# A change to a kernel

A Trainium2 kernel in raw Bass. Each change is traced through the code before it is run; then its result is given, and at the end why.

## The inputs

From the reference program:

~~~python
D_MODEL = 1024
BATCH = 1
SEQ = 128
DEPTH = 2
DEC_BATCH = 1
DEC_SEQ = 256
PAST_LEN = 128
GRID_W = 64
N_MIXERS = 2
N_MLSTM_LAYERS = (DEPTH + 1) // 2
N_ATTN_LAYERS = DEPTH // 2
EPS = 1e-6
M_HEADS = 4
M_DQK = D_MODEL // (2 * M_HEADS)
M_DV = D_MODEL // M_HEADS
M_CHUNK = 128
M_CONV_W = 3
M_QK_DIM = 2 * M_HEADS * M_DQK
M_V_DIM = M_HEADS * M_DV
M_IN_DIM = M_QK_DIM + M_V_DIM + M_V_DIM + 4 * M_HEADS
M_F_BIAS_LO = 3.0
M_F_BIAS_HI = 6.0
A_HEADS = 16
A_KV_HEADS = 4
A_HEAD_DIM = D_MODEL // A_HEADS
A_ROPE_AXIS = A_HEAD_DIM // 2
ROPE_THETA = 10000.0
Q_BLOCK = 128
A_QKV_DIM = (A_HEADS + 2 * A_KV_HEADS) * A_HEAD_DIM
P_HEADS = 8
P_NKEYS = 128
P_NEXPERTS = P_NKEYS * P_NKEYS
P_DKEY = 256
P_TOPK = 16
P_TOKEN_BLOCK = 128
kernel_name = 'hybrid_mlstm_gqa_peer_diffusion_step'
~~~

The reference program's inputs, by name, type and shape:

~~~text
x_prompt: float32 [1, 128, 1024]
x_sample: float32 [1, 256, 1024]
state_mlstm_C: float32 [1, 1, 2, 4, 128, 256]
state_mlstm_n: float32 [1, 1, 2, 4, 128]
state_mlstm_m: float32 [1, 1, 2, 4]
cache_attn_k: float32 [1, 1, 4, 128, 64]
cache_attn_v: float32 [1, 1, 4, 128, 64]
c: float32 [1, 1024]
c_ctx: float32 [1024]
ada_w: float32 [2, 1024, 6144]
ada_b: float32 [2, 6144]
norm_g: float32 [2, 2, 1024]
final_g: float32 [1024]
mlstm_w_in: float32 [1, 1024, 3088]
mlstm_conv_w: float32 [1, 3, 1024]
mlstm_conv_b: float32 [1, 1024]
mlstm_gate_b: float32 [1, 16]
mlstm_head_g: float32 [1, 1024]
mlstm_w_out: float32 [1, 1024, 1024]
attn_w_qkv: float32 [1, 1024, 1536]
attn_q_g: float32 [1, 64]
attn_k_g: float32 [1, 64]
attn_w_out: float32 [1, 1024, 1024]
peer_w_q: float32 [2, 1024, 2048]
peer_subkeys: float32 [2, 8, 2, 128, 128]
peer_u: float32 [2, 16384, 1024]
peer_v: float32 [2, 16384, 1024]
~~~

## The kernel

This version passes the check below. Parts that the changes do not touch are left out, as marked.

~~~python
import concourse.bass as bass
from concourse import mybir
from contextlib import ExitStack
import numpy as np
F32 = mybir.dt.float32
U32 = mybir.dt.uint32
ALU = mybir.AluOpType
ACT = mybir.ActivationFunctionType
AX = mybir.AxisListType
P = 128
D = 1024
KC = D // P
EPS = 1e-6
DEPTH = 2
MH, DQK, DV = 4, 128, 256
KSCALE = DQK ** -0.5
AH, AKV, HD = 16, 4, 64
ASCALE = HD ** -0.5
QKV = (AH + 2 * AKV) * HD
PH, NKEYS, TOPK = 8, 128, 16
NSETS = 2 * PH
EXPERTS = NKEYS * NKEYS
SLOTS = PH * TOPK
GS = 2
GROUPS = SLOTS // GS
QUARTERS = 4
QH = PH // QUARTERS
RING = 6
WC = 256
WRING = 3
BANKS = 6
NEG = -1.0e30
SIDE_PLACES = [(0, 1, 3, 4, 5), (1, 3, 5), (1, 3, 5), (0, 1, 3, 4, 5), (1, 3, 5), (1, 3, 5)]
BLOCKS = {"P": [0], "S": [1, 2]}
COND = [0, 1, 1]
# ... lines 36 to 42 left out
NSMALL = _at
def plan():
    def norm(l, w, g):
        for b in BLOCKS[g]:
            yield ("NORM", l, w, b)
            yield ("NT", l, w, b)
    def mlstm(g):
        nb = len(BLOCKS[g])
        yield from norm(0, 0, g)
        yield from (("MLQK", g, h) for h in range(2))
        for h in range(2):
            yield ("CONV", g, h)
            yield ("MLV", g, h)
        yield ("MLG", g)
        for d in range(2):
            order = list(range(nb))[::1 - 2 * d]
            for n, b in enumerate(order):
                yield ("MLA", g, d, b)
                yield ("MLB", g, d, b)
                if g == "P" or n < nb - 1:
                    yield ("MLC", g, d, b)
        yield ("MLN", g)
        yield from (("MLO", g, h) for h in range(2))
        yield ("T2", 0, g)
        yield from (("OUT", 0, g, h) for h in range(2))
    def attention(g):
        nb = len(BLOCKS[g])
        yield from norm(1, 0, g)
        yield from (("AQKV", g, h) for h in range(3))
        if g == "S":
            yield ("AC", g)
        yield from (("AN", g, b) for b in range(nb))
        yield from (("AT", g, b) for b in range(nb))
        yield from (("AS", g, b, kv) for b in range(nb) for kv in range(AKV))
        yield ("T2", 1, g)
        yield from (("OUT", 1, g, h) for h in range(2))
    def choice(l, g, b, quarters, queries):
        for q in quarters:
            if queries:
                yield ("PQ", l, g, q)
            yield from ((k, l, g, b, q) for k in ("PS", "PT", "PC", "PG"))
    def cost(s):
        both = "S" in s
        return {"MLQK": 13, "MLV": 13, "MLO": 13, "OUT": 13, "PQ": 13, "AQKV": 13, "AS": 11, "MOD": 10}.get(s[0], 0) / (2 - both) \
            or {"MLA": 8, "MLG": 8, "MLN": 10, "PS": 4, "PC": 5, "PG": 7, "PT": 5, "AN": 12, "CONV": 6, "NT": 4}.get(s[0], 6)
    def spread(l, b, steps):
        steps = list(steps)
        total = sum(cost(s) for s in steps)
        done = spent = 0
        chosen = QUARTERS - sum(s[0] == "PG" and (s[1], BLOCKS[s[2]][s[3]]) == (l, b) for s in steps)
        for s in steps:
            upto = min(int((GROUPS - 4) * spent / total), chosen * GROUPS // QUARTERS)
            if upto > done:
                yield ("GROUPS", l, b, done, upto)
                done = upto
            yield s
            spent += cost(s)
            chosen += s[0] == "PG" and (s[1], BLOCKS[s[2]][s[3]]) == (l, b)
        yield ("GATE", l, b)
        yield ("GROUPS", l, b, done, GROUPS)
        yield ("FIN", l, b)
    yield ("INIT",)
    yield from (("MOD", 0, q) for q in range(2))
    context = list(mlstm("P"))
    for s in context:
        if s == ("MLB", "P", 0, 0):
            yield ("MOD", 0, 2)
        if s == ("MLC", "P", 0, 0):
            yield ("MOD", 0, 3)
        if s == ("MLB", "P", 1, 0):
            yield ("MOD", 0, 4)
        if s == ("MLC", "P", 1, 0):
            yield ("MOD", 0, 5)
        yield s
    yield from norm(0, 1, "P")
    for q in range(QUARTERS):
        yield ("PQ", 0, "P", q)
        yield ("PS", 0, "P", 0, q)
        if q == 0:
            yield from ((k, 0, "P", 0, 0) for k in ("PT", "PC", "PG"))
    rest = [(k, 0, "P", 0, q) for q in range(1, QUARTERS) for k in ("PT", "PC", "PG")]
    first, others, every = range(1), range(1, QUARTERS), range(QUARTERS)
    yield from spread(0, 0, [*rest, *mlstm("S"), *norm(0, 1, "S"), *choice(0, "S", 0, first, True)])
    yield from spread(0, 1, [*choice(0, "S", 0, others, True), *choice(0, "S", 1, every, False),
                             *(("MOD", 1, q) for q in range(6))])
    yield from spread(0, 2, [*attention("P"), *norm(1, 1, "P"), *choice(1, "P", 0, every, True)])
    yield from spread(1, 0, [*attention("S"), *norm(1, 1, "S"), *choice(1, "S", 0, first, True)])
    yield from spread(1, 1, [*choice(1, "S", 0, others, True), *choice(1, "S", 1, every, False), ("FG",), ("YOUT", 0)])
    yield from spread(1, 2, [("YOUT", 1)])
    yield ("YOUT", 2)
PLAN = list(plan())
def in_order(who):
    late = {"P": (), "A": ("NT", "MLQK", "MLV", "MLO", "AQKV", "PQ", "OUT", "T2", "PS"),
            "D": ("NT", "MLQK", "MLV", "MLO", "AQKV", "PQ", "OUT", "T2", "PS", "MOD")}[who]
    order, i = [], 0
    while i < len(PLAN):
        if PLAN[i][0] in late and PLAN[i + 1][0] == "GROUPS":
            order += [i + 1, i]
            i += 2
        else:
            order.append(i)
            i += 1
    return order
def psum_tiles(s):
    k = s[0]
    nb = len(BLOCKS[s[1]]) if len(s) > 1 and s[1] in ("P", "S") else 0
    if k == "MOD":
        return "AADADADD"
    if k == "NT":
        return "AD"
    if k == "MLQK":
        return "AAAA"
    if k in ("MLV", "MLO", "AQKV"):
        return "A" * (2 * nb)
    if k == "MLG":
        return "DD"
    if k == "MLA":
        return "DDA"
    if k == "MLB":
        return "AD" * MH if s[1] == "S" else "D" * MH
    if k == "MLC":
        return "D" * (1 + MH)
    if k == "T2":
        return "A" * (2 * len(BLOCKS[s[2]]) + 2)
    if k == "OUT":
        return "D" * (2 * len(BLOCKS[s[2]]))
    if k == "PQ":
        return "AAAA"
    if k == "PS":
        return "D" if s[4] else "DAA"
    if k == "AC":
        return "A"
    if k == "AT":
        return "AAA"
    if k == "AS":
        return "AAAADDDDD"
    if k in ("GATE", "FG"):
        return "AA"
    return ""
MOD_ROWS, MOD_COLUMNS = (0, 1, 3, 5), (2, 4, 6, 7)
def weight_tiles(s, A):
    k = s[0]
    def cols(w, first, n, per):
        w = w.rearrange("(k p) n -> p k n", p=P)
        return [(w[:, :, (first + j) * WC:(first + j + 1) * WC], per * (j + 1) - 1) for j in range(n)]
    if k == "MOD":
        w = A["ada_w"][s[1]].rearrange("(p k) n -> p k n", p=P)
        return [(w[:, :, (4 * s[2] + j) * WC:(4 * s[2] + j + 1) * WC], MOD_ROWS[j]) for j in range(4)]
    if k == "MLQK":
        return cols(A["mlstm_w_in"][0], 2 * s[2], 2, 2)
    if k == "MLV":
        return cols(A["mlstm_w_in"][0], 4 + 2 * s[2], 2, len(BLOCKS[s[1]]))
    if k == "MLO":
        return cols(A["mlstm_w_in"][0], 8 + 2 * s[2], 2, len(BLOCKS[s[1]]))
    if k == "AQKV":
        return cols(A["attn_w_qkv"][0], 2 * s[2], 2, len(BLOCKS[s[1]]))
    if k == "OUT":
        w = A["mlstm_w_out"] if s[1] == 0 else A["attn_w_out"]
        return cols(w[0], 2 * s[3], 2, len(BLOCKS[s[2]]))
    if k == "PQ":
        return cols(A["peer_w_q"][s[1]], 2 * s[3], 2, 2)
    if k == "PS":
        n = 2 * QH * NKEYS
        return [(A["subkeys"][s[1], :, s[4] * n:(s[4] + 1) * n], 0)]
    return []
def weight_loads(A):
    loads, turns, free_at, tiles = [], {}, {}, 0
    early = True
    for s in PLAN:
        for src, last in weight_tiles(s, A):
            n = len(loads)
            place = n % (WRING + RING * GS) if early else n % WRING
            turns[place] = turns.get(place, 0) + 1
            loads.append((src, place, turns[place], free_at.get(place, 0)))
            free_at[place] = tiles + last + 1
        tiles += len(psum_tiles(s))
        early = early and s[0] != "PS"
    return loads
ACT_ENDS = ("INIT", "CONV")
IDLE = {"P": ("INIT", "NORM", "CONV", "MLN", "PT", "PC", "PG", "AN", "FIN", "YOUT"), "A": ("PT", "PC", "OUT", "FIN"),
        "D": ("INIT", "MLQK", "PQ", "AQKV", "T2", "AC", "GATE", "FG")}
def dve_ends(s):
    return s[0] in ("MLV", "MLG", "MLB", "MLN", "MLO", "OUT", "PT", "PC", "PG", "AN", "FIN", "YOUT", "NORM") \
        or (s[0] == "MOD" and s[2] in (1, 4))
def needed(i, who):
    s = PLAN[i]
    def after(*kinds):
        return max(j for j in range(i) if PLAN[j][0] in kinds) + 1
    if s[0] in ("MLQK", "MLV", "MLG", "PQ", "AQKV"):
        return after("NT")
    if s[0] == "MOD":
        return after("INIT")
    if s[0] == "MLO" and who == "P":
        return after("NT")
    if s[0] == "OUT" and who == "P":
        return after("T2")
    if s[0] == "PS" and who != "D":
        return after("PQ")
    if s[0] == "AS" and who == "P":
        return after("AT")
    return i
def has_side(order, ring):
    return ring in SIDE_PLACES[order]
def side_sums(n):
    return sum(has_side(g // GROUPS, g % RING) for g in range(n))
def trunk(nc, A, O):
    ctx = ExitStack()
    with ctx:
        def sb(name, shape, dt=F32):
            return ctx.enter_context(nc.sbuf_tensor(name, shape, dt))
        def sem(name):
            return ctx.enter_context(nc.semaphore(name))
        rows = sb("rows", [P, RING * GS, 2 * D])
        wt = sb("wt", [P, WRING, KC * WC])
        x = sb("x", [P, 3, D])
        xb = sb("xb", [P, 2, D])
        hT = sb("hT", [P, KC, 2 * P])
        small = sb("small", [P, NSMALL])
        diag = sb("diag", [P, RING * GS, P])
        eidx = sb("eidx", [P, 3, SLOTS], U32)
        gate = sb("gate", [P, 3, SLOTS])
        act_in = sb("act_in", [P, RING, GS])
        act_out = sb("act_out", [P, RING, GS])
        wv = sb("wv", [P, RING, GS])
        cs = sb("cs", [P, KC, 32])
        side = sb("side", [P, D])
        modT = sb("modT", [P, DEPTH, 48, 2])
        gain = sb("gain", [P, DEPTH, 2, KC, 2])
        mod_rows = sb("mod_rows", [P, 2, WC])
        st = sb("st", [P, 256])
        ARENA = 8220
        arena = sb("arena", [P, ARENA])
        def cst(name):
            a, n = SMALL[name]
            return small[:, a:a + n]
# ... lines 278 to 284 left out
        def area(at, *shape):
            n = 1
            for v in shape:
                n *= v
            assert at + n <= ARENA, (at, shape)
            a = arena[:, at:at + n]
            if len(shape) == 2:
                a = a.rearrange("p (a b) -> p a b", b=shape[1])
            if len(shape) == 3:
                a = a.rearrange("p (a b c) -> p a b c", b=shape[1], c=shape[2])
            return a, at + n
# ... lines 296 to 302 left out
        W = xn[:, 0:512].rearrange("p (h n) -> p h n", n=P)
        WT = xn[:, 512:1024].rearrange("p (h n) -> p h n", n=P)
        Nn = sb("Nn", [P, MH, DV + 1])
        Nflat = Nn[:].rearrange("p a b -> p (a b)")
        gbc = Nflat[:, 0:D]
        final_gain = hT[:].rearrange("p a b -> p (a b)")[:, 0:D]
        qkv, at = area(D, 2, QKV)
        qTa, at = area(at, AH // 2, 2 * P)
        kTa, at = area(at, AKV, 3 * P)
        kdup, at = area(at, AKV, 2, HD)
        vc = xn[:, 3 * 2 * P:D].rearrange("p (v n) -> p v n", n=HD)
        sq20 = area(D + 2 * QKV, 20 * HD)[0]
        prA = [hT[:].rearrange("p a b -> p (a b)")[:, i * 3 * P:(i + 1) * 3 * P] for i in range(4)]
        pTa = [xn[:, i * 3 * P:(i + 1) * 3 * P] for i in range(2)]
        qTp, at = area(D, NSETS, 2 * P)
        sc, at = area(at, NSETS, NKEYS)
        cand, at = area(at, PH // 2, TOPK * TOPK)
        top1 = Nflat[:, 0:256].rearrange("p (s k) -> p s k", k=TOPK)
        i1f = Nflat[:, 256:512].rearrange("p (s k) -> p s k", k=TOPK)
        topc = Nflat[:, 512:640].rearrange("p (s k) -> p s k", k=TOPK)
        pij = Nflat[:, 640:896].rearrange("p (a s) -> p a s", a=2)
        i1u = xn[:, 0:256].bitcast(U32).rearrange("p (s k) -> p s k", k=TOPK)
        posu = xn[:, 256:384].bitcast(U32).rearrange("p (s k) -> p s k", k=TOPK)
        piju = xn[:, 384:640].bitcast(U32).rearrange("p (a s) -> p a s", a=2)
        e12 = xn[:, 640:896].rearrange("p (a s) -> p a s", a=2)
        def cols(a, n):
            return st[:, a:a + n]
        ssq, ms, sd, rstd = (cols(i * 20, 20) for i in range(4))
        ig = cols(80, 16).rearrange("p (b d h) -> p b d h", b=2, d=2)
        nlf = cols(96, 16).rearrange("p (b d h) -> p b d h", b=2, d=2)
        bt = cols(112, 32).rearrange("p (b n) -> p b n", b=2)
        rcol = cols(144, 16).rearrange("p (b d h) -> p b d h", b=2, d=2)
        mst = cols(160, 8).rearrange("p (d h) -> p d h", d=2)
        rall, rmx, nMp = cols(168, 4), cols(172, 4), cols(176, 4)
        t12, ae = cols(180, 8), cols(188, 8)
        dww, dw = cols(196, 8), cols(204, 8)
        den, rden = cols(212, 4), cols(216, 4)
        mpp = cols(220, 4)
        smx, nsmx, rsum, rrs = cols(224, 4), cols(228, 4), cols(232, 4), cols(236, 4)
        gsum, grec = cols(240, 8), cols(248, 8)
        gtmp = xn[:, 0:128].rearrange("p (a n) -> p a n", a=4)
        gates_all = gtmp[:, 0].rearrange("p (b n) -> p b n", b=2)
        acc = ctx.enter_context(nc.psum_tensor("acc", [P, D], F32))
        banks = [ctx.enter_context(nc.psum_tensor(f"bank{i}", [P, 512], F32)) for i in range(BANKS)]
        inputs_in = sem("inputs_in")
        w_in = [sem(f"weights_in{i}") for i in range(WRING + RING * GS)]
        loads = weight_loads(A)
        rows_in = [sem(f"rows_in{i}") for i in range(RING * GS)]
        tile_full = sem("tile_full")
        act_freed, dve_freed = sem("act_emptied_tile"), sem("dve_emptied_tile")
        freed = {"A": act_freed, "D": dve_freed}
        act_step, dve_step = sem("act_step"), sem("dve_step")
        act_chain, dve_chain = sem("act_chain"), sem("dve_chain")
        zeroed = sem("zeroed")
        squares, mean_sq, root = sem("squares"), sem("mean_sq"), sem("root")
        convolved, abs_gate, soft_gate, log_gate = sem("convolved"), sem("abs_gate"), sem("soft_gate"), sem("log_gate")
        decay_rows, maxima, probs_raw = sem("decay_rows"), sem("maxima"), sem("probs_raw")
        carry_in, carry_exp, state_in, state_out = sem("carry_in"), sem("carry_exp"), sem("state_in"), sem("state_out")
        key_pairs, cache_in, row_max, kv_done = sem("key_pairs"), sem("cache_in"), sem("row_max"), sem("kv_done")
        tops, top_exp, experts_chosen = sem("tops"), sem("top_exp"), sem("experts_chosen")
        dots, gelus, weighted, diags, summed = sem("dots"), sem("gelus"), sem("weighted"), sem("diags"), sem("summed")
        side_summed, side_zero = sem("side_summed"), sem("side_zero")
        sum_read, y_done, stored = sem("sum_read"), sem("y_done"), sem("stored")
        def places(who):
            owner, seen = [], {}
            place = {"first": 0, "chain": 0}
            before = []
            total = {"A": 0, "D": 0, "acts": 0, "dves": 0}
            for s in PLAN:
                before.append((len(owner), total["A"], total["D"], total["acts"], total["dves"]))
                for e in psum_tiles(s):
                    total[e] += 1
                    owner.append((e, total[e]))
                total["acts"] += s[0] in ACT_ENDS
                total["dves"] += dve_ends(s)
            def begin(i):
                place["first"] = before[i][0]
                return (0, 0, 0, 0, 0) if PLAN[i][0] in (*IDLE[who], "GROUPS") else before[needed(i, who)]
            def tile(j):
                return banks[(place["first"] + j) % BANKS]
            def full(j):
                return place["first"] + j + 1
            def by(j):
                return freed[owner[place["first"] + j][0]]
            def emptied(j):
                return owner[place["first"] + j][1]
            def next_of(sem, k=1):
                key = id(sem)
                seen[key] = seen.get(key, 0) + k
                return seen[key]
            def one():
                place["chain"] += 1
                return 1
            def noted():
                return place["chain"]
            return begin, tile, full, by, emptied, next_of, one, noted
        def weight_place(i):
            a = wt[:, i, :] if i < WRING else rows[:, i - WRING, :]
            return a.rearrange("p (k n) -> p k n", k=KC)
        def tok(b):
            return slice(b * P, (b + 1) * P)
        GORDER = [(0, 0), (0, 1), (0, 2), (1, 0), (1, 1), (1, 2)]
        def run_groups(eng, s, body, last_ones):
            _, l, b, lo, hi = s
            order = GORDER.index((l, b))
            base = order * GROUPS
            def straight(g0, g1):
                for g in range(g0, g1):
                    n = base + g
                    body(order, n, g * GS, n % RING, n // RING, g)
            g = lo
            if g < 3:
                straight(g, min(3, hi))
                g = min(3, hi)
            whole = (hi - g) // RING
            if whole >= 2:
                with eng.Fori(0, whole) as i:
                    for k in range(RING):
                        n = base + g + k
                        body(order, i * RING + n, i * (RING * GS) + (g + k) * GS, n % RING, i + n // RING, None)
                g += whole * RING
            straight(g, hi)
            if hi == GROUPS:
                last_ones(order, base + GROUPS)
        block = ctx.enter_context(nc.Block())
        @block.sync
        def _(sp):
            sp.dma_start(small[:], A["small"]).then_inc(inputs_in, 16)
            sp.dma_start(x[:, 0, :], A["x_prompt"][0]).then_inc(inputs_in, 16)
            sp.dma_start(x[:, 1:3, :], A["x_sample"][0].rearrange("(b p) n -> p b n", p=P)).then_inc(inputs_in, 16)
            for src, place, turn, free in loads:
                if free:
                    sp.wait_ge(tile_full, free)
                to = weight_place(place)
                if len(src.shape) == 2:
                    to = to.rearrange("p k n -> p (k n)")[:, 0:src.shape[1]]
                sp.dma_start(to, src).then_inc(w_in[place], 16)
        @block.gpsimd
        def _(pool):
            for n, (l, b) in enumerate(GORDER):
                for g in range(n * GROUPS, (n + 1) * GROUPS):
                    if g % (GROUPS // QUARTERS) == 0:
                        pool.wait_ge(experts_chosen, g // (GROUPS // QUARTERS) + 1)
                    if g >= RING:
                        pool.wait_ge(summed, g - RING + 1)
                        if side_sums(g - RING + 1):
                            pool.wait_ge(side_summed, side_sums(g - RING + 1))
                    for j in range(GS):
                        r = (g % RING) * GS + j
                        slot = (g - n * GROUPS) * GS + j
                        nc.gpsimd.indirect_dma_start(
                            out=rows[:, r, :], out_offset=None, in_=A["uv"],
                            in_offset=bass.IndirectOffsetOnAxis(ap=eidx[:, b, slot:slot + 1], axis=0))\
                            .then_inc(rows_in[r], 16)
        @block.tensor
        def _(pe):
            begin, tile, full, by, emptied, next_of, one, noted = places("P")
            used = [0]
            def open_tile(j):
                if full(j) > BANKS:
                    pe.wait_ge(by(j - BANKS), emptied(j - BANKS))
                return tile(j)
            def mm(out, lhsT, rhs, start, stop):
                return nc.tensor.matmul(out, lhsT, rhs, start=start, stop=stop)
            def weights():
                _, place, turn, _ = loads[used[0]]
                used[0] += 1
                pe.wait_ge(w_in[place], 16 * turn)
                return weight_place(place)
            def product(out, lhs, rhs):
                for k in range(KC):
                    last = mm(out, lhs(k), rhs(k), k == 0, k == KC - 1)
                return last
            def transposes(out, ins):
                for i, a in enumerate(ins):
                    last = nc.tensor.transpose(out[:, i * P:(i + 1) * P], a, ident)
                return last
            def by_token(n_tiles, blocks):
                for j in range(n_tiles):
                    w = weights()
                    for b in range(blocks):
                        t = open_tile(j * blocks + b)
                        product(t[:, 0:WC], lambda k: hT[:, k, tok(b)], lambda k: w[:, k, :]).then_inc(tile_full, 1)
            def by_feature(n_tokens):
                for j in range(2):
                    w = weights()
                    for i in range(2):
                        t = open_tile(2 * j + i)
                        product(t[:, 0:n_tokens], lambda k: w[:, k, i * P:(i + 1) * P],
                                lambda k: hT[:, k, 0:n_tokens]).then_inc(tile_full, 1)
            def on_all_partitions(j, column):
                for i in range(2):
                    t = open_tile(j + i)
                    for k in range(4):
                        last = mm(t[:, k * P:(k + 1) * P], column(4 * i + k).to_broadcast([P, P]), ident, True, True)
                    last.then_inc(tile_full, 1)
            def add_up(order, n, ring, first):
                pe.wait_ge(diags, n + 1)
                for j in range(GS - has_side(order, ring)):
                    r = ring * GS + j
                    for h in range(2):
                        last = nc.tensor.matmul(acc[:, h * 512:(h + 1) * 512], diag[:, r, :],
                                                rows[:, r, D + h * 512:D + (h + 1) * 512],
                                                start=first and j == 0, stop=True, skip_group_check=True)
                last.then_inc(summed, 1)
            def group(order, n, slot, ring, turn, g):
                if g == 2 and n >= GROUPS:
                    pe.wait_ge(sum_read, n // GROUPS)
                if g is None or g >= 2:
                    add_up(order, n - 2, (ring - 2) % RING, g == 2)
            def last_groups(order, n):
                add_up(order, n - 2, (n - 2) % RING, False)
                add_up(order, n - 1, (n - 1) % RING, False)
            pe.wait_ge(inputs_in, 48)
            for n_entry in in_order("P"):
                s = PLAN[n_entry]
                k = s[0]
                tiles, by_act, by_dve, acts, dves = begin(n_entry)
# ... lines 521 to 526 left out
                if dves:
                    pe.wait_ge(dve_step, dves)
                if k == "GROUPS":
                    run_groups(pe, s, group, last_groups)
                    continue
                if k == "MOD":
                    for j in range(5):
# ... lines 534 to 540 left out
                        if j:
                            t = open_tile(MOD_COLUMNS[j - 1])
                            pe.wait_ge(by(MOD_ROWS[j - 1]), emptied(MOD_ROWS[j - 1]))
                            for i in range(2):
                                last = mm(t[:, 2 * i:2 * i + 2], mod_rows[:, (j - 1) % 2, i * P:(i + 1) * P], cst("pick"), True, True)
                            last.then_inc(tile_full, 1)
                elif k == "NT":
# ... lines 548 to 556 left out
                elif k == "MLG":
# ... lines 558 to 564 left out
                    for b in range(nb):
                        for d in range(2):
                            mm(t[:, b * 16 + d * 4:b * 16 + d * 4 + 4], tri[:, d, :], nlf[:, b, d, :], True, True)
                        last = mm(t[:, b * 16 + 8:b * 16 + 16], ones, nlf[:, b].rearrange("p d h -> p (d h)"), True, True)
                    last.then_inc(tile_full, 1)
                elif k == "MLA":
                    _, g, d, b = s
                    pe.wait_ge(decay_rows, next_of(decay_rows))
                    t = open_tile(0)
                    mm(t[:], ones, W.rearrange("p h n -> p (h n)"), True, True).then_inc(tile_full, 1)
                    t = open_tile(1)
                    for h in range(MH):
                        last = mm(t[:, h * P:(h + 1) * P], cv[:, h, tok(b)], cv[:, 4 + h, tok(b)], True, True)
                    last.then_inc(tile_full, 1)
                    pe.wait_ge(by(1), emptied(1))
                    transposes(open_tile(2), [W[:, h, :] for h in range(MH)]).then_inc(tile_full, 1)
                elif k == "MLB":
                    _, g, d, b = s
                    per = 2 if g == "S" else 1
                    if g == "S" and b == d:
                        pe.wait_ge(state_in, next_of(state_in, 32))
                    for h in range(MH):
                        if g == "S":
                            t = open_tile(per * h)
                            mm(t[:, 0:DV + 1], cv[:, h, tok(b)], Cst[:, h, :], True, True).then_inc(tile_full, 1)
                        t = open_tile(per * h + per - 1)
                        mm(t[:, 0:DV + 1], WT[:, h, :], va[:, b, h, :], True, True).then_inc(tile_full, 1)
                elif k == "MLC":
                    _, g, d, b = s
                    transposes(open_tile(0), [cv[:, 4 + h, tok(b)] for h in range(MH)]).then_inc(tile_full, 1)
                    pe.wait_ge(by(0), emptied(0))
                    for h in range(MH):
                        t = open_tile(1 + h)
                        mm(t[:, 0:DV + 1], W[:, h, :], va[:, b, h, :], True, True).then_inc(tile_full, 1)
                elif k == "T2":
                    _, l, g = s
                    src = hm if l == 0 else qkv
                    for b in range(len(BLOCKS[g])):
                        for i in range(2):
# ... lines 604 to 608 left out
                elif k == "PQ":
                    by_feature(P * len(BLOCKS[s[2]]))
                elif k == "PS":
                    _, l, g, b, part = s
                    w = weights().rearrange("p k n -> p (k n)")
                    t = open_tile(0)
                    for q in range(2 * QH):
                        last = mm(t[:, q * P:(q + 1) * P], qTp[:, 2 * QH * part + q, tok(b)], w[:, q * NKEYS:(q + 1) * NKEYS], True, True)
                    last.then_inc(tile_full, 1)
                    if part == 0:
# ... lines 619 to 632 left out
                elif k == "AS":
                    _, g, b, kv = s
                    nk = 1 if g == "P" else 3
                    for i in range(4):
                        h = kv * 4 + i
                        half = slice((h % 2) * HD, (h % 2 + 1) * HD)
                        t = open_tile(i)
                        mm(t[:, 0:nk * P], qTa[half, h // 2, tok(b)], kTa[half, kv, 0:nk * P], True, True)\
                            .then_inc(tile_full, 1)
                    def values(i):
                        pe.wait_ge(by(4 + i), emptied(4 + i))
                        for c in range(nk):
                            v = vc[:, kv, :] if nk == 3 and c == 0 else \
                                qkv[:, c - (nk == 3), (AH + AKV + kv) * HD:(AH + AKV + kv + 1) * HD]
                            last = mm(out[:, i * HD:(i + 1) * HD], pTa[i % 2][:, c * P:(c + 1) * P], v,
                                      c == 0, c == nk - 1)
                        return last
# ... lines 650 to 663 left out
        def _(act):
            begin, tile, full, by, emptied, next_of, one, noted = places("A")
            sent = {"stored": 0, "state_out": 0}
            def f(out, in_, func, **kw):
                return nc.scalar.activation(out, in_, func, **kw)
            def copy_tile(j, out, n=512, view=None):
                act.wait_ge(tile_full, full(j))
                t = tile(j)[:, 0:n]
                f(out, view(t) if view else t, ACT.Copy).then_inc(act_freed, 1)
            def rsqrt_parts(src, n=D):
                f(xn, src, ACT.Square, accum_out=ssq[:, 0:1]).then_inc(squares, 1)
                act.wait_ge(mean_sq, next_of(mean_sq))
                f(sd[:, 0:1], ms[:, 0:1], ACT.Sqrt).then_inc(root, 1)
            def diagonals(order, n, ring):
                act.wait_ge(weighted, n + 1)
                for j in range(GS - has_side(order, ring)):
                    last = f(diag[:, ring * GS + j, :], ident, ACT.Copy, scale=wv[:, ring, j:j + 1])
                last.then_inc(diags, 1)
            def group(order, n, slot, ring, turn, g):
                act.wait_ge(dots, n + 1)
                f(act_out[:, ring, :], act_in[:, ring, :], ACT.Gelu).then_inc(gelus, 1)
                if g != 0:
                    diagonals(order, n - 1, (ring - 1) % RING)
            def last_groups(order, n):
                diagonals(order, n - 1, (n - 1) % RING)
            def store(out, in_):
                act.dma_start(out, in_).then_inc(stored, 16)
                sent["stored"] += 1
            act.wait_ge(inputs_in, 48)
            for n_entry in in_order("A"):
                s = PLAN[n_entry]
                k = s[0]
                tiles, by_act, by_dve, acts, dves = begin(n_entry)
# ... lines 697 to 704 left out
                if dves:
                    act.wait_ge(dve_step, dves)
                if k == "GROUPS":
                    run_groups(act, s, group, last_groups)
                    continue
# ... lines 710 to 721 left out
                elif k == "NT":
# ... lines 723 to 725 left out
                    t = tile(0)
                    place = tok(b - (b > 0))
                    for q in range(4):
                        last = f(hT[:, q, place], t[:, q * P:(q + 1) * P], ACT.Identity,
                                 scale=gain[:, l, w, q, c:c + 1], bias=modT[:, l, 24 * w + q, c:c + 1])
                    last.then_inc(act_freed, 1)
# ... lines 732 to 756 left out
                elif k == "MLA":
                    _, g, d, b = s
                    if g == "S" and b == d:
                        act.dma_start(Cst[:, :, 0:DV], A["state_mlstm_C"][0, 0, d].rearrange("h p v -> p h v"))\
                            .then_inc(state_in, 16)
                        act.dma_start(Cst[:, :, DV], A["state_mlstm_n"][0, 0, d].rearrange("h p -> p h"), allow_slow_non_contiguous=True)\
                            .then_inc(state_in, 16)
                    act.wait_ge(maxima, next_of(maxima))
# ... lines 765 to 776 left out
                elif k == "MLC":
# ... lines 778 to 780 left out
                    if g == "P":
                        act.wait_ge(by(MH), emptied(MH))
                        act.dma_start(O["new_C"][0, 0, d].rearrange("h p v -> p h v"), Cst[:, :, 0:DV]).then_inc(state_out, 16)
                        act.dma_start(O["new_n"][0, 0, d].rearrange("h p -> p h"), Cst[:, :, DV], allow_slow_non_contiguous=True).then_inc(state_out, 16)
                        act.dma_start(O["new_m"][0, 0, d:d + 1, :], mst[0:1, d, :]).then_inc(state_out, 16)
                        sent["state_out"] += 3
# ... lines 787 to 796 left out
                elif k == "T2":
                    _, l, g = s
                    nb = len(BLOCKS[g])
                    for b in range(nb):
                        for i in range(2):
                            act.wait_ge(tile_full, full(2 * b + i))
                            t = tile(2 * b + i)
                            if l == 0:
                                for q in range(4):
                                    last = f(hT[:, 4 * i + q, tok(b)], t[:, q * P:(q + 1) * P], ACT.Copy,
                                             scale=cst("head_g")[:, 4 * i + q:4 * i + q + 1])
                            else:
                                last = f(hT[:, 4 * i:4 * i + 4, tok(b)], t[:].rearrange("p (q n) -> p q n", n=P), ACT.Copy)
                            last.then_inc(act_freed, 1)
                    for i in range(2):
                        copy_tile(2 * nb + i, gbc[:, i * 512:(i + 1) * 512])
                elif k == "PQ":
                    _, l, g, q = s
                    n = P * len(BLOCKS[g])
                    for i in range(4):
                        copy_tile(i, qTp[:, 4 * q + i, 0:n], n)
                elif k == "PS":
                    _, l, g, b, part = s
                    for i in range(2 * (part == 0)):
                        copy_tile(1 + i, xb[:, GORDER.index((l, BLOCKS[g][b])) % 2, i * 512:(i + 1) * 512])
                elif k == "PG":
                    tc = topc[:, s[4] * QH:(s[4] + 1) * QH, :]
                    act.wait_ge(tops, next_of(tops))
# ... lines 825 to 852 left out
                elif k == "AS":
                    _, g, b, kv = s
                    n = P if g == "P" else 3 * P
                    for i in range(4):
                        act.wait_ge(row_max, next_of(row_max))
# ... lines 858 to 867 left out
                elif k == "YOUT":
                    b = s[1]
                    rsqrt_parts(x[:, b, :])
                    act.wait_ge(y_done, next_of(y_done))
                    store(O["y_prompt"][0] if b == 0 else O["y_sample"][0, tok(b - 1), :], x[:, b, :])
            act.wait_ge(stored, 16 * sent["stored"])
            act.wait_ge(state_out, 16 * sent["state_out"])
        @block.vector
        def _(dve):
            begin, tile, full, by, emptied, next_of, one, noted = places("D")
            V = nc.vector
            def bc(ap, n):
                return ap.unsqueeze(len(ap.shape)).to_broadcast([*ap.shape, n])
            def rsqrt(n, width):
                V.tensor_scalar(ms[:, 0:n], ssq[:, 0:n], 1.0 / width, EPS, ALU.mult, ALU.add).then_inc(mean_sq, 1)
                dve.wait_ge(root, next_of(root))
                V.reciprocal(rstd[:, 0:n], sd[:, 0:n]).then_inc(dve_chain, one())
                dve.wait_ge(dve_chain, noted())
# ... lines 886 to 904 left out
            def weigh(b, n, slot, ring):
                dve.wait_ge(gelus, n + 1)
                g = gate[:, b, slot:slot + GS] if isinstance(slot, int) else gate[:, b, bass.ds(slot, GS)]
                V.tensor_tensor(wv[:, ring, :], act_out[:, ring, :], g, ALU.mult).then_inc(weighted, 1)
            def add_up(n, ring):
                dve.wait_ge(weighted, n + 1)
                V.scalar_tensor_tensor(side[:], rows[:, ring * GS + GS - 1, D:2 * D], wv[:, ring, GS - 1:GS], side[:],
                                       ALU.mult, ALU.add).then_inc(side_summed, 1)
            def group(b, place):
                def body(order, n, slot, ring, turn, g):
                    if g == 0:
                        V.memset(side[:], 0.0).then_inc(side_zero, 1)
                        dve.wait_ge(side_zero, n // GROUPS + 1)
                    for j in range(GS):
                        r = ring * GS + j
                        dve.wait_ge(rows_in[r], turn * 16 + 16)
                        last = V.tensor_tensor_reduce(out=rows[:, r, 0:D], in0=rows[:, r, 0:D], in1=xb[:, place, :],
                                                      scale=1.0, scalar=0.0, op0=ALU.mult, op1=ALU.add,
                                                      accum_out=act_in[:, ring, j:j + 1])
                    last.then_inc(dots, 1)
                    if g != 0:
                        weigh(b, n - 1, slot - GS, (ring - 1) % RING)
                        if has_side(order, (ring - 1) % RING):
                            add_up(n - 1, (ring - 1) % RING)
                return body
            def last_groups(b):
                def body(order, n):
                    weigh(b, n - 1, SLOTS - GS, (n - 1) % RING)
                    if has_side(order, (n - 1) % RING):
                        add_up(n - 1, (n - 1) % RING)
                return body
            V.memset(cs[:], 0.0).then_inc(zeroed, 1)
            dve.wait_ge(inputs_in, 48)
            for n_entry in in_order("D"):
                s = PLAN[n_entry]
                k = s[0]
                tiles, by_act, by_dve, acts, dves = begin(n_entry)
# ... lines 942 to 949 left out
                if dves:
                    dve.wait_ge(dve_step, dves)
                if k == "GROUPS":
                    if s[3] == 0:
                        dve.wait_ge(experts_chosen, QUARTERS * GORDER.index((s[1], s[2])) + 1)
                    run_groups(dve, s, group(s[2], GORDER.index((s[1], s[2])) % 2), last_groups(s[2]))
                    continue
                if noted():
# ... lines 958 to 976 left out
                elif k == "NT":
# ... lines 978 to 980 left out
                    t = tile(1)
                    place = tok(b - (b > 0))
                    for q in range(4):
                        last = V.tensor_scalar(hT[:, 4 + q, place], t[:, q * P:(q + 1) * P], gain[:, l, w, 4 + q, c:c + 1],
                                               modT[:, l, 24 * w + 4 + q, c:c + 1], ALU.mult, ALU.add)
                    last.then_inc(dve_freed, 1)
# ... lines 987 to 1006 left out
                elif k == "MLG":
# ... lines 1008 to 1026 left out
                    if g == "P":
                        V.memset(mst, 0.0).then_inc(dve_chain, one())
                    else:
                        V.tensor_copy(mst.rearrange("p d h -> p (d h)"), cst("m0")).then_inc(dve_chain, one())
                    dve.wait_ge(tile_full, full(1))
# ... lines 1032 to 1061 left out
                elif k == "MLB":
                    _, g, d, b = s
                    for h in range(MH):
                        if g == "S":
# ... lines 1066 to 1069 left out
                            dve.wait_ge(by(2 * h + 1), emptied(2 * h + 1))
                        else:
                            dve.wait_ge(tile_full, full(h))
                            t = tile(h)
# ... lines 1074 to 1084 left out
                    if d == 0:
                        V.tensor_tensor(out, Nn[:, :, 0:DV], bc(rden, DV), ALU.mult).then_inc(dve_step, 1)
                    else:
                        V.tensor_tensor(Nn[:, :, 0:DV], Nn[:, :, 0:DV], bc(rden, DV), ALU.mult).then_inc(dve_chain, one())
                        dve.wait_ge(dve_chain, noted())
# ... lines 1090 to 1286 left out
                elif k == "FIN":
                    _, l, b = s
                    dve.wait_ge(summed, (GORDER.index((l, b)) + 1) * GROUPS)
                    dve.wait_ge(side_summed, side_sums((GORDER.index((l, b)) + 1) * GROUPS))
                    V.tensor_tensor(xn, acc[:], side[:], ALU.add).then_inc(sum_read, 1)
                    dve.wait_ge(sum_read, next_of(sum_read))
# ... lines 1293 to 1302 left out
_OUTS = [("y_prompt", (1, 128, 1024)), ("y_sample", (1, 256, 1024)), ("new_C", (1, 1, 2, 4, 128, 256)),
# ... lines 1304 to 1307 left out
    def by_feature(a):
        return np.ascontiguousarray(a).reshape(-1, P).T
    def everywhere(a):
        return np.broadcast_to(np.ascontiguousarray(a).reshape(1, -1), (P, a.size))
# ... lines 1312 to 1331 left out
def kernel(**inputs):
# ... lines 1333 to 1342 left out
    A = {n: nc.dram_tensor(f"in_{n}", a.shape, mybir.dt.from_np(a.dtype), kind="ExternalInput").ap() for n, a in arrays.items()}
    O = {n: nc.dram_tensor(f"out_{n}", shape, F32, kind="ExternalOutput").ap() for n, shape in _OUTS}
# ... lines 1345 to 1348 left out
~~~

## The check

Each version is built for the chip and then run in the instruction-level simulator with its race detector on. The run must end, and the outputs must be finite and agree with the reference within bounds. A version can fail by a data race, a semaphore race, a deadlock, NaN or inf, wrong values, a read of memory that it has not written, or a refusal by the build. The simulator fills memory that was never written with NaN and refuses most reads of bytes that still belong to an earlier tile.

## Change 1, to the kernel above

~~~diff
--- before.py
+++ after.py
@@ -118,8 +118,7 @@
     for q in range(QUARTERS):
         yield ("PQ", 0, "P", q)
         yield ("PS", 0, "P", 0, q)
-        if q == 0:
-            yield from ((k, 0, "P", 0, 0) for k in ("PT", "PC", "PG"))
+    yield from ((k, 0, "P", 0, 0) for k in ("PT", "PC", "PG"))
     rest = [(k, 0, "P", 0, q) for q in range(1, QUARTERS) for k in ("PT", "PC", "PG")]
     first, others, every = range(1), range(1, QUARTERS), range(QUARTERS)
     yield from spread(0, 0, [*rest, *mlstm("S"), *norm(0, 1, "S"), *choice(0, "S", 0, first, True)])
@@ -131,6 +130,7 @@
     yield from spread(1, 2, [("YOUT", 1)])
     yield ("YOUT", 2)
 PLAN = list(plan())
+FIRST_SCORES = ("PS", 0, "P", 0, 0)
 def in_order(who):
     late = {"P": (), "A": ("NT", "MLQK", "MLV", "MLO", "AQKV", "PQ", "OUT", "T2", "PS"),
             "D": ("NT", "MLQK", "MLV", "MLO", "AQKV", "PQ", "OUT", "T2", "PS", "MOD")}[who]
@@ -142,6 +142,11 @@
         else:
             order.append(i)
             i += 1
+    if who == "D":
+        for k in ("PG", "PC", "PT"):
+            i = PLAN.index((k, 0, "P", 0, 0))
+            order.remove(i)
+            order.insert(order.index(PLAN.index(FIRST_SCORES)) + 1, i)
     return order
 def psum_tiles(s):
     k = s[0]
@@ -207,17 +212,16 @@
     return []
 def weight_loads(A):
     loads, turns, free_at, tiles = [], {}, {}, 0
-    early = True
-    for s in PLAN:
+    last_early = PLAN.index(("PS", 0, "P", 0, QUARTERS - 1))
+    for i, s in enumerate(PLAN):
         for src, last in weight_tiles(s, A):
             n = len(loads)
-            place = n % (WRING + RING * GS) if early else n % WRING
+            place = n % (WRING + RING * GS) if i <= last_early else n % WRING
             turns[place] = turns.get(place, 0) + 1
             loads.append((src, place, turns[place], free_at.get(place, 0)))
             free_at[place] = tiles + last + 1
         tiles += len(psum_tiles(s))
-        early = early and s[0] != "PS"
-    return loads
+    return loads, free_at
 ACT_ENDS = ("INIT", "CONV")
 IDLE = {"P": ("INIT", "NORM", "CONV", "MLN", "PT", "PC", "PG", "AN", "FIN", "YOUT"), "A": ("PT", "PC", "OUT", "FIN"),
         "D": ("INIT", "MLQK", "PQ", "AQKV", "T2", "AC", "GATE", "FG")}
@@ -228,6 +232,8 @@
     s = PLAN[i]
     def after(*kinds):
         return max(j for j in range(i) if PLAN[j][0] in kinds) + 1
+    if s in [(k, *FIRST_SCORES[1:]) for k in ("PT", "PC", "PG")] and who == "D":
+        return PLAN.index(FIRST_SCORES) + 1
     if s[0] in ("MLQK", "MLV", "MLG", "PQ", "AQKV"):
         return after("NT")
     if s[0] == "MOD":
@@ -346,7 +352,7 @@
         banks = [ctx.enter_context(nc.psum_tensor(f"bank{i}", [P, 512], F32)) for i in range(BANKS)]
         inputs_in = sem("inputs_in")
         w_in = [sem(f"weights_in{i}") for i in range(WRING + RING * GS)]
-        loads = weight_loads(A)
+        loads, last_use = weight_loads(A)
         rows_in = [sem(f"rows_in{i}") for i in range(RING * GS)]
         tile_full = sem("tile_full")
         act_freed, dve_freed = sem("act_emptied_tile"), sem("dve_emptied_tile")
@@ -450,6 +456,8 @@
                     for j in range(GS):
                         r = (g % RING) * GS + j
                         slot = (g - n * GROUPS) * GS + j
+                        if g < RING:
+                            pool.wait_ge(tile_full, last_use[WRING + r])
                         nc.gpsimd.indirect_dma_start(
                             out=rows[:, r, :], out_offset=None, in_=A["uv"],
                             in_offset=bass.IndirectOffsetOnAxis(ap=eidx[:, b, slot:slot + 1], axis=0))\
~~~

### Trace

1. Hunks in order.
 - `plan`: PT, PC and PG of quarter 0 move from after PS0 to after PS3.
 - `FIRST_SCORES` and `in_order("D")`: on the vector queue only, these three move back to just behind PS0.
 - `weight_loads`: the early region ends at PS3 and the load list comes with `free_at`. Touches `wt`, `rows` and `w_in[0..14]`.
 - `needed`: for "D", the three steps take their counts from the position after PS0.
 - `trunk`: unpacks `loads, last_use`.
 - gpsimd: a new `tile_full` wait before the first `RING` groups' gathers into `rows`.

2. Vector order. The loop inserts PG, then PC, then PT, each directly behind PS0, which gives PS0, PT, PC, PG, PQ1, PS1, PQ2, PS2, PQ3, PS3. PS0 is followed by PQ1, so the late swap with GROUPS does not touch it. The `who == "D"` test leaves the tensor and scalar queues in PLAN order: PQ0, PS0, PQ1, PS1, PQ2, PS2, PQ3, PS3, PT, PC, PG. The scalar engine therefore meets its own PG part only after PQ3 and PS3.

3. Does moving steps break `dve_step` numbering? `dve_ends` counts PT, PC and PG but neither PQ nor PS. No increment lies between PS0 and PT in either order, so the sequence of values is unchanged. The three steps own no PSUM tile, so `dve_freed` is also counted in the same order: PS0, PS1, PS2, PS3.

4. Weight places. There are 3 + 6*2 = 15 places. The later PS loads for context quarters 1 to 3, and PQ1 to PQ3, now may use places in `rows`. Can a gather overwrite a weight still being read? The first gather into `rows[:, r]` happens for `g < RING`, r = 0..11, and waits `pool.wait_ge(tile_full, last_use[WRING + r])`. `free_at` stores `tiles + last + 1`, the count at which the last product from that place is done. All places from 3 up are filled only at `i <= last_early`, so the final `free_at` entry is that last use. All 12 keys exist, because INIT through PS3 loads far more than 15 tiles (MOD alone gives 24). This closes, and an early load in turn waits `free` before refilling.

5. After the early region, `n % WRING` continues on `wt`. `turns` and `free_at` are kept per place, so `w_in[place]` still reaches `16 * turn` in order and the reuse wait stays correct. The place switch closes.

6. Now the cross-engine waits inside the moved steps. Scalar PG shows `act.wait_ge(tops, next_of(tops))` and reads `topc`. The pair `tops, top_exp` makes a round trip: vector produces `tops`, scalar computes the exponential and signals `top_exp`. The vector lines for PG are left out (as is `top16`). What can be told from printed lines about the return leg? `weigh` multiplies by `gate[:, b, ...]` on the vector engine, and the waits there include `gelus` and, at the start of GROUPS, `experts_chosen`; none is for `top_exp`. The printed tensor, scalar and gpsimd lines do not wait on `top_exp` either. The softmax scratch `gsum, grec` and the gates thus most naturally finish in vector PG after the wait on `top_exp`. That wait itself is not printed.

7. Can vector PG's wait be met? Number the tiles from s at PS0, which has "DAA": s to s+2. PQ1 "AAAA" takes s+3 to s+6. PS1 "D" takes s+7. PQ2 takes s+8 to s+11. PS2 takes s+12. PQ3 takes s+13 to s+16. PS3 takes s+17.
 `open_tile` demands that the tile six earlier be emptied: `pe.wait_ge(by(j - BANKS), emptied(j - BANKS))`.
 - PQ1's s+6 needs s: the vector engine emptied it in PS0, before PT. Met.
 - PS1's s+7 needs s+1, and PQ2's s+8 to s+11 need s+2 to s+5: emptied by the scalar engine. Met.
 - PS2's s+12 needs s+6, scalar. Met.
 - PQ3's s+13 needs s+7: PS1's tile, owner "D".
 
 PS1 on the vector queue stands behind PG.

8. Follow the wait. The tensor engine stops at PQ3's first tile, waiting for `dve_freed` to count PS1. The scalar engine copies PQ2, passes PS1 and PS2 with no tile of its own, then stops in `copy_tile(0, ...)` of PQ3 at `act.wait_ge(tile_full, full(j))`. It has not reached its PG. The vector engine, in PG, waits for scalar's exponential. Vector waits for scalar, scalar for tensor, tensor for vector: a closed cycle on every schedule, given the wait of step 6.

9. Was it closed before the change? Quarter 0's PT, PC and PG stood before PQ1 on all three queues, so scalar served PG before any copy of PQ1. The change lifts that only for the scalar and tensor queues. Vector queue order is strict FIFO by the Trainium skill's TensorE page, so PS1 cannot overtake PG.

10. A second question: is the same-engine order PT to PC to PG kept? Formerly `dves` before PC included PT's `dve_step`, and before PG also PC's. Now all three get `PLAN.index(FIRST_SCORES) + 1`, whose `dves` covers neither, so `dve.wait_ge(dve_step, dves)` no longer fences them. The Trainium skill's VectorE page says that the drain between vector instructions does not make a read after write safe. The `if noted():` branch may fence the `dve_chain` part, but an instruction that signals `dve_step` is outside that count. Whether PT's or PC's signalling instruction writes what the next step reads is left out, so a race is possible but not shown.

11. Other readers of the moved steps. `pool.wait_ge(experts_chosen, 1)` for the first gathers still counts quarter 0 first, and the new `tile_full` wait is met by tensor progress alone if PQ3 and PS3 can run. It adds no cycle of its own.

12. Weighing. The weight placement and the gather guard hold. The moved vector PG meets a scalar partner left behind PQ3, while PQ3's first bank needs the vector's PS1: a cycle resting on one unprinted wait, which the existence of `top_exp` strongly implies. The lost `dve_step` fence is a possible race beside it. The forecast is a hang in the first choice of experts, with a vector data race as the second candidate.

Verdict before the run: it deadlocks (chance of passing: 10 in 100).

### Result

The version deadlocked.

~~~text
DeadlockException: Deadlock detected!
simulate(): machine quiescent with 8 timeline(s) still parked — deadlock:
  Core 0: ACT waits for DVE, DVE waits for ACT.
  The program has branches, so an instruction said to be still to come may never run.
  Core 0: ACT is stuck at I-8928 (EventSemaphore, just after kernel.py:676): dve_emptied_tile (Sem130) is 55 and must be >= 56. DVE I-12569 (TensorCopy, kernel.py:1172) would add 1, but comes 7 instructions after I-12556, where DVE is stuck; 172 more instructions would add to it.
  Core 0: DVE is stuck at I-12556 (TensorReduce, kernel.py:1222): top_exp (Sem155) is 0 and must be >= 1. ACT I-8955 (Activation, kernel.py:676) would add 1, but comes 17 instructions after I-8928, where ACT is stuck; 23 more instructions would add to it.
  Core 0: SP is stuck at I-151 (DMACopy, kernel.py:445): tile_full (Sem128) is 118 and must be >= 130. PE I-4348 (Matmult, kernel.py:474) would add 1, but comes 5 instructions after I-4343, where PE is stuck; 417 more instructions would add to it.
  Core 0: PE is stuck at I-4343 (EventSemaphore, just before kernel.py:474): dve_emptied_tile (Sem130) is 55 and must be >= 56. DVE I-12569 (TensorCopy, kernel.py:1172) would add 1, but comes 7 instructions after I-12556, where DVE is stuck; 172 more instructions would add to it.
  Core 0: PL is stuck at I-357 (RegisterMove, just before kernel.py:461): tile_full (Sem128) is 118 and must be >= 119. PE I-4348 (Matmult, kernel.py:474) would add 1, but comes 5 instruction
~~~

## Trying a fix

Step 8 found this cycle's vector leg: DVE awaits `top_exp` 1. ACT and PE await `dve_emptied_tile` 56, PS1's tile, though at PS2's entry counts (`tile_full` 118), likely, not PQ3. Scalar PG must also follow PS0. Restoring `before[i][4]` mends step 10's fence; moving vector PG later would undo more.

~~~diff
--- before.py
+++ after.py
@@ -143,5 +143,5 @@
             order.append(i)
             i += 1
-    if who == "D":
+    if who != "P":
         for k in ("PG", "PC", "PT"):
             i = PLAN.index((k, 0, "P", 0, 0))
@@ -233,5 +233,5 @@
     def after(*kinds):
         return max(j for j in range(i) if PLAN[j][0] in kinds) + 1
-    if s in [(k, *FIRST_SCORES[1:]) for k in ("PT", "PC", "PG")] and who == "D":
+    if s in [(k, *FIRST_SCORES[1:]) for k in ("PT", "PC", "PG")] and who != "P":
         return PLAN.index(FIRST_SCORES) + 1
     if s[0] in ("MLQK", "MLV", "MLG", "PQ", "AQKV"):
@@ -384,5 +384,8 @@
             def begin(i):
                 place["first"] = before[i][0]
-                return (0, 0, 0, 0, 0) if PLAN[i][0] in (*IDLE[who], "GROUPS") else before[needed(i, who)]
+                if PLAN[i][0] in (*IDLE[who], "GROUPS"):
+                    return (0, 0, 0, 0, 0)
+                counts = before[needed(i, who)]
+                return (*counts[:4], before[i][4]) if PLAN[i][1:] == FIRST_SCORES[1:] else counts
             def tile(j):
                 return banks[(place["first"] + j) % BANKS]
~~~

ACT now serves PG before PQ1, so DVE gets `top_exp`, reaches PS1 and frees tile 56. Tile counts for the moved steps stop at PS0, and their `dve_step` counts again cover PT and PC, all signalled earlier on DVE. PE keeps the relaxed PS waits, and the early weight places stay. The remaining risk is a race hidden by the hang, in the gathers over `rows` or in PS1 after PG without its former `dve_step` count; both look disjoint or guarded. Chance of passing: 86 in 100.

The patched version passed the check.

The run confirms that the cycle is gone; the patched version was not run on a chip. The patch cures the fault. "frees tile 56" is false: 56 is the count of vector-emptied tiles, and PS1's tile is number 114. Scalar gives up its late PG. Moving vector's PG behind PS3 is another place to mend (not run). That the remaining accesses of PS1 and PG are disjoint or guarded rests partly on left-out lines; only the passing check speaks for it. The `before[i][4]` hunk was not tested alone, so its need is unproven.

## Why change 1 failed

Each engine meets its waits in queue order, and a count computed from plan order at a step's start binds like a bank's reuse does. A wait for work that stands behind the partner's own wait cannot end when that wait in turn needs work behind this one. Here scalar waits for vector's count 56, which PS1 gives behind PG, and vector's PG waits for the `top_exp` that scalar gives only in its own PG. The lines that wait on the start counts are left out; that the stop is at PS2's start is inferred from `needed`, from `tile_full` at 118 and from the awaited count 56. The code and the Trainium skill's strict FIFO for scalar and vector make a chip hang likewise (not run). Before the change, PG stood before PQ1 on all queues.

The trace in hindsight. The outcome was reached by a partly wrong route: PG before PS1 on the vector queue is right, the stopping place is not. Steps 6 and 7 decided it. Step 6 guessed vector's wait on `top_exp` from left-out lines; the message confirms it.

Step 8 is false where scalar "passes PS1 and PS2 with no tile of its own, then stops in `copy_tile(0, ...)` of PQ3": it stops at PS2's start. "The tensor engine stops at PQ3's first tile" is false: `tile_full` is 118, so it stops before PS2's tile, 119. "Scalar for tensor" is false: scalar waits for vector.

Step 7's bank count holds, but the lock it names is only next in line, and its "Met" for PS2 covers the bank alone, not the count at PS2's start. Step 12 repeats the cycle through PQ3's first bank, which the run did not reach. Step 10's lost fence is restored in the patched version.

To carry over. When a step is moved on one engine's queue only, list every wait the other engines meet before their half of it, including counts computed from the plan order at a step's start and not only bank reuse, and check that none needs work now behind the moved step.
